# A change to a kernel

A Trainium2 kernel in Tile. Each change is traced through the code before it is run; then its result is given, and at the end why.

## The inputs

From the reference program:

~~~python
D_MODEL = 1024
BATCH = 1
SEQ = 512
DEPTH = 2
DEC_BATCH = 1
DEC_SEQ = 256
PAST_LEN = 128
GRID_W = 64
HEAD_DIM = 64
D_FF = 2752
NORM_EPS = 1e-6
ROPE_THETA = 10000.0
Q_BLOCK = 128
NA_HEADS = 8
NA_WIN_ROWS = 8
NA_WIN_COLS = 16
MLA_HEADS = 8
MLA_Q_RANK = 384
MLA_KV_RANK = 256
MLA_NOPE_DIM = 64
MLA_ROPE_DIM = 32
MLA_V_DIM = 64
GQA_HEADS = 16
GQA_KV_HEADS = 4
N_EVEN = (DEPTH + 1) // 2
N_ODD = DEPTH // 2
NA_WIDTH = NA_HEADS * HEAD_DIM
AB_IN_WIDTH = 3 * NA_WIDTH + MLA_Q_RANK + MLA_KV_RANK + MLA_ROPE_DIM
AB_OUT_WIDTH = NA_WIDTH + MLA_HEADS * MLA_V_DIM
C_OUT_WIDTH = GQA_HEADS * HEAD_DIM
C_IN_WIDTH = C_OUT_WIDTH + 2 * GQA_KV_HEADS * HEAD_DIM
kernel_name = "hybrid_grid_encoder_na_mla_gqa"
_drawn_inputs = setup_inputs
def setup_inputs(seed: int = 0) -> dict:
    key = jax.random.key(seed)
    ks = jax.random.split(key, 24)
    def dense(k, shape, fan_in):
        return jax.random.normal(k, shape, jnp.float32) * (fan_in ** -0.5)
    def gain(k, shape):
        return 1.0 + 0.02 * jax.random.normal(k, shape, jnp.float32)
    return {
        "x_prompt": jax.random.normal(ks[0], (BATCH, SEQ, D_MODEL), jnp.float32),
        "x_sample": jax.random.normal(ks[1], (DEC_BATCH, DEC_SEQ, D_MODEL), jnp.float32),
        "norm_ffn1": gain(ks[2], (DEPTH, D_MODEL)),
        "ffn1_wg": dense(ks[3], (DEPTH, D_MODEL, D_FF), D_MODEL),
        "ffn1_wu": dense(ks[4], (DEPTH, D_MODEL, D_FF), D_MODEL),
        "ffn1_wd": dense(ks[5], (DEPTH, D_FF, D_MODEL), D_FF),
        "norm_mix": gain(ks[6], (DEPTH, D_MODEL)),
        "ab_w_in": dense(ks[7], (N_EVEN, D_MODEL, AB_IN_WIDTH), D_MODEL),
        "ab_na_bias": 0.02 * jax.random.normal(ks[8], (N_EVEN, NA_HEADS, 2 * NA_WIN_ROWS - 1, 2 * NA_WIN_COLS - 1), jnp.float32),
        "ab_q_norm": gain(ks[9], (N_EVEN, MLA_Q_RANK)),
        "ab_w_uq": dense(ks[10], (N_EVEN, MLA_Q_RANK, MLA_HEADS * (MLA_NOPE_DIM + MLA_ROPE_DIM)), MLA_Q_RANK),
        "ab_kv_norm": gain(ks[11], (N_EVEN, MLA_KV_RANK)),
        "ab_w_ukv": dense(ks[12], (N_EVEN, MLA_KV_RANK, MLA_HEADS * (MLA_NOPE_DIM + MLA_V_DIM)), MLA_KV_RANK),
        "ab_w_out": dense(ks[13], (N_EVEN, AB_OUT_WIDTH, D_MODEL), AB_OUT_WIDTH),
        "c_w_in": dense(ks[14], (N_ODD, D_MODEL, C_IN_WIDTH), D_MODEL),
        "c_q_norm": gain(ks[15], (N_ODD, HEAD_DIM)),
        "c_k_norm": gain(ks[16], (N_ODD, HEAD_DIM)),
        "c_w_out": dense(ks[17], (N_ODD, C_OUT_WIDTH, D_MODEL), C_OUT_WIDTH),
        "norm_ffn2": gain(ks[18], (DEPTH, D_MODEL)),
        "ffn2_wg": dense(ks[19], (DEPTH, D_MODEL, D_FF), D_MODEL),
        "ffn2_wu": dense(ks[20], (DEPTH, D_MODEL, D_FF), D_MODEL),
        "ffn2_wd": dense(ks[21], (DEPTH, D_FF, D_MODEL), D_FF),
        "final_norm": gain(ks[22], (D_MODEL,)),
    }
def setup_inputs(seed=0):
    import zlib
    import numpy as np
    out = dict(_drawn_inputs(seed))
    spreads = {}
    factors = {'norm_ffn1': 4.479,
     'norm_mix': 8.0,
     'ab_na_bias': 8.0,
     'ab_q_norm': 8.0,
     'ab_kv_norm': 8.0,
     'c_q_norm': 8.0,
     'c_k_norm': 8.0,
     'norm_ffn2': 5.111,
     'final_norm': 2.825}
    for name, (base, spread) in spreads.items():
        noise = np.random.default_rng([zlib.crc32(name.encode()), seed]).standard_normal(out[name].shape)
        drawn = base * np.exp(spread * noise) if base else spread * noise
        out[name] = __import__('jax').numpy.asarray(drawn.astype(out[name].dtype))
    for name, factor in factors.items():
        out[name] = (out[name] * factor).astype(out[name].dtype)
    return out
~~~

## The kernel

This version passes the check below. Parts that the changes do not touch are left out, as marked.

~~~python
from collections import deque
from contextlib import ExitStack
import numpy as np
import concourse.bass as bass
import concourse.tile as tile
from concourse import mybir
from concourse.masks import make_identity
F32 = mybir.dt.float32
F32R = mybir.dt.float32r
AF = mybir.ActivationFunctionType
ALU = mybir.AluOpType
AX = mybir.AxisListType
E = mybir.EngineType
NOSYNC = mybir.DependencyInfo(mybir.DependencyClass.NoSync, mybir.DependencyReason.DATA)
P = 128
D = 1024
KT = D // P
DFF = 2752
NP_, NS = 512, 256
T = NP_ + NS
TT = T // P
PR, SR, GW = NP_ // 64, NS // 64, 64
EPS = 1e-6
HD = 64
NAH, MH, GH, GKV = 8, 8, 16, 4
# ... lines 26 to 28 left out
TH = T // 2
HALVES = (slice(0, TH), slice(TH, T))
# ... lines 31 to 45 left out
class Weights:
    def __init__(self, k, pool, tag, bufs):
        self.k, self.pool, self.tag, self.bufs = k, pool, tag, bufs
        self.todo, self.raw, self.ready = deque(), deque(), []
# ... lines 50 to 52 left out
    def entry(self, load, prepare):
        self.todo.append((load, prepare))
    def fetch(self, n):
        while len(self.raw) < n and len(self.raw) < len(self.todo):
            self.raw.append(self.todo[len(self.raw)][0]())
    def push(self, i, phases=9):
        while self.todo and len(self.ready) <= i:
            self.fetch(1)
            self.ready.append([0, self.todo.popleft()[1](self.raw.popleft()), None])
        if len(self.ready) <= i:
            return
        r = self.ready[i]
        while r[0] < phases:
            if not hasattr(r[1], "send"):
                r[0], r[2] = 9, r[1]
                break
            try:
                next(r[1])
                r[0] += 1
            except StopIteration as e:
                r[0], r[2] = 9, e.value
# ... lines 74 to 76 left out
    def get(self, ahead=0):
        self.prefetch(1 + ahead)
        return self.ready.pop(0)[2]
class Filler:
    def __init__(self, gen):
        self.gen, self.done, self.credit, self.over = gen, set(), 0.0, False
    def step(self):
# ... lines 84 to 103 left out
class Kernel:
    def __init__(self, tc, ctx, I):
        self.tc, self.nc, self.ctx, self.I = tc, tc.nc, ctx, I
        nc = self.nc
        self.const = ctx.enter_context(tc.tile_pool(name="const", bufs=1))
        self.dram = ctx.enter_context(tc.tile_pool(name="dram", bufs=1, space=bass.MemoryType.DRAM))
# ... lines 110 to 122 left out
        self.wp = ctx.enter_context(tc.tile_pool(name="w", bufs=3))
        self.gu = Weights(self, self.wp, "gu", 4)
        self.side = "right"
        self.anchor = None
        self.hpool = self.xpool = None
    def pool(self, name, bufs=1, side="left", **kw):
        return self.tc.tile_pool(name=name, bufs=bufs, side=side, reuse_waits="tile", **kw)
    def psum_pool(self, name, bufs=1):
        return self.tc.tile_pool(name=name, bufs=bufs, space=bass.MemoryType.PSUM, reuse_waits="tile")
    def other(self):
        return "left" if self.side == "right" else "right"
    def load_weight(self, parts, rows, n):
        raw = self.wp.tile([P, 1024], F32, tag="raw", name="raw")
        for view, src in parts(raw):
# ... lines 137 to 172 left out
        self.xp = p
# ... lines 174 to 179 left out
    def load_x(self, src, psum, stage, gain):
        nc = self.nc
        raws, g = [], None
        for i in range(TT):
# ... lines 184 to 186 left out
            if i == 0:
                g = gain()
            if i in (1, 3):
                self.gu.fetch(i // 2 + 1)
        for i, raw in enumerate(raws):
            c = slice(i * P, (i + 1) * P)
            for half in range(2):
                ps = psum.tile([P, 512], F32, tag="ps", name="ps")
# ... lines 195 to 205 left out
                self.norm_half(0, psum.tile([P, 512], F32, tag="ps", name="ps"), g)
                self.gu.prefetch(2)
        self.rstd(self.ms, 3, TT)
        for q in (1, 0):
            for j in range(KT):
                self.spill(j, q)
        return g
    def raw_stats(self, stage, raw, i):
        if i == 0:
            self.ms = self.const.tile([P, TT], F32, tag="ms", name="ms", bufs=2)
        sq = stage.tile([P, D], F32, name="xsq")
        self.nc.scalar.activation(out=sq, in_=raw, func=AF.Square, accum_out=self.ms[:, i:i + 1])
    def rstd(self, ms, a=0, b=TT, src=None):
        nc = self.nc
        nc.vector.tensor_scalar(out=ms[:, a:b], in0=ms[:, a:b] if src is None else src, scalar1=1.0 / D, scalar2=EPS, op0=ALU.mult, op1=ALU.add)
        nc.gpsimd.tensor_tensor(out=self.rc[:, a:b], in0=ms[:, a:b], in1=self.expo[:, a:b], op=ALU.pow)
    def spread(self, j, gain, q):
        nc = self.nc
        x, h, l = (t[:, j, HALVES[q]] for t in (self.x, self.h, self.l))
        nc.scalar.activation(out=h, in_=x, func=AF.Copy, scale=gain[:, j:j + 1])
        nc.vector.scalar_tensor_tensor(out=l, in0=x, scalar=gain[:, j:j + 1], in1=f32(h), op0=ALU.mult, op1=ALU.subtract)
        self.square(j, q)
    def square(self, j, q):
        nc = self.nc
        c = HALVES[q]
        if j == 0:
            nc.scalar.activation(out=self.ss[:, c], in_=self.x[:, j, c], func=AF.Square)
        else:
            sq = self.xp.tile([P, TH], F32, tag="sq", name="sq", bufs=2)
# ... lines 235 to 241 stand in the diff
    def norm_parts(self, q, ps, gain):
        nc = self.nc
        rr = self.rstd_rows(q, ps)
        x = self.xn[q]
# ... lines 246 to 248 left out
        yield
        for j in range(KT):
            nc.vector.scalar_tensor_tensor(out=x[:, j], in0=self.x[:, j, HALVES[q]], scalar=gain[:, j:j + 1], in1=rr,
                                           op0=ALU.mult, op1=ALU.mult)
            if j % 2:
# ... lines 254 to 256 left out
                pairs.append((hi, lo, x[:, j - 1:j + 1]))
                if len(pairs) > 1:
                    low(*pairs.pop(0))
                    yield
        low(*pairs[0])
    def rstd_cols(self, ps, tiles=range(TT), exact=True):
        nc = self.nc
        a, b = tiles[0], tiles[-1] + 1
        if exact:
            sh = self.xp.tile([P, T], F32R, tag="sq", name="ssh", bufs=2)
            sl = self.xp.tile([P, T], F32R, tag="sq", name="ssl", bufs=2)
# ... lines 268 to 276 left out
        ms = self.const.tile([P, TT], F32, tag="ms", name="ms", bufs=2)
        self.rstd(ms, a, b, ps[:, :2 * TT].rearrange("p (t two) -> p t two", two=2)[:, a:b, 0])
    def rstd_rows(self, q, ps):
        nc = self.nc
        n = TT // 2
# ... lines 282 to 287 left out
        for m, r in enumerate((rh, rl)):
            d = self.xp.tile([P, n, P], F32R, tag="sq", name="diag", bufs=2)
            nc.vector.tensor_tensor(out=d, in0=ident, in1=f32(r).rearrange("p (t o) -> p t o", o=1).broadcast_to([P, n, P]), op=ALU.mult)
            nc.tensor.matmul(ps[:, :TH], self.onesr, d.rearrange("p t c -> p (t c)"), start=m == 0, stop=m == 1)
        return ps[:, :TH]
    def gains(self, name, row):
        g = self.const.tile([P, KT], F32, name=f"g_{name}_{row}")
# ... lines 295 to 297 left out
    NS = 20
    OPS = {1: "b11", 2: "b21", 3: "b22", 4: "t4", 5: "t1", 6: "t2", 7: "t3"}
    def split_high(self, raw, pool=None, tag="gu", bufs=4, n=1024):
# ... lines 301 to 305 left out
    def plan_ffn(self, n, wg, wu, wd):
        nf = DFF // P
        F = self.F[n] = Obj()
        cols = lambda w, t: w.rearrange("(k p) f -> p k f", p=P)[:, :, t * P:(t + 1) * P]
        def both(raw, ws=(wg, wu)):
            r = raw.rearrange("p (k s c) -> p k s c", k=KT, s=2)
            return [(r[:, :, s, :], w.rearrange("(k p) f -> p k f", p=P)[:, :, nf * P:]) for s, w in enumerate(ws)]
        whole = lambda src: lambda raw: [(raw.rearrange("p (k c) -> p k c", k=KT), src)]
# ... lines 314 to 318 left out
        F.tq = [self.dram.tile([7, P, 2, TH], F32, name=f"tq{n}_{q}") for q in range(self.NS // 4)]
        F.rest = [self.dram.tile([P, T], F32, name=f"rest{n}_{q}") for q in range(2)]
        F.wd, F.U = wd, {}
        F.ahead = self.NS // 4 - (n == 0)
        for i in self.DOWN:
            if i == 0:
                self.plan_rest(wd)
                continue
            for q in range(self.NS // 4):
# ... lines 328 to 342 stand in the diff
        c = 4 * q + b - 1
        src = F.wd[:self.NS * P].rearrange("(t p) d -> p t d", p=P)[:, c:c + 3:2, 512 * (a - 1):512 * a]
        self.nc.sync.dma_start(out=tile.rearrange("p (m c) -> p m c", m=2), in_=src)
        return tile
    def plan_down(self, F, i, q):
        tt = self.nc.vector.tensor_tensor
        new = lambda: self.wp.tile([P, 1024], F32, tag="raw", name="raw")
        block = lambda a, b: lambda: self.load_block(new(), F, q, a, b)
# ... lines 351 to 354 left out
        def first():
            F.A[q] = self.load_block(new(), F, q, 1, 1)
            return F.A[q]
        def unit(pick, out=None, a=None, b=None, op=ALU.subtract):
            def gen(raw):
                t = lambda n: raw if n == "raw" else getattr(F, n)[q]
                if out:
                    tt(out=t(out), in0=t(a), in1=t(b), op=op)
                yield
                u = self.split_high(t(pick))
                yield
                self.split_low(t(pick), u)
                return u
            return gen
        self.gu.entry(*{
            1: lambda: (first if q < self.RAW else lambda: stash("A", 1, 1), unit("raw")),
            4: lambda: (lambda: stash("C", 2, 2), unit("C")),
            5: lambda: (block(2, 1), unit("C", "C", "raw", "C", ALU.add)),
            6: lambda: (lambda: None, unit("C", "C", "C", "A")),
            7: lambda: (block(2, 1), unit("raw", "raw", "A", "raw")),
            2: lambda: (block(1, 2), unit("raw", "A", "raw", "C")),
            3: lambda: (lambda: None, unit("A")),
# ... lines 377 to 381 left out
    def mm3h(self, out, wh, wl, xh, xl, start, stop, more=False):
        nc = self.nc
        pairs = [(wh, xh), (wh, xl)] + ([(wl, xh)] if wl is not None else [])
# ... lines 385 to 387 left out
    def ffn(self, n, gain, kind, done, after, final, jobs):
        F = self.F[n]
        other = self.other()
        with ExitStack() as ctx:
            ctx.enter_context(self.tc.manual_schedule(engines={E.PE, E.DVE, E.Activation, E.SP}))
            F.ring = ring = ctx.enter_context(self.pool("ring", side=other))
            F.early = ctx.enter_context(self.pool("early", side=other))
            F.A, F.C = {}, {}
            self.tu = Weights(self, ring, "t", 2)
            self.plan_acts(F, ring)
            with ExitStack() as cb:
                p = cb.enter_context(self.pool("combb", side=other))
                for m in ("b22", "t1", "t2", "t3"):
# ... lines 401 to 421 stand in the diff
            U[t, "a"] = self.split_high(g)
        elif n == 1:
            self.split_low(g, U[t, "a"])
        elif n == 2:
            U[t, "d"] = self.split_high(u[:, H:], F.evac, "gd", 2, H) if t else self.split_high(u[:, H:], n=H)
        elif n == 3:
            self.split_low(u[:, H:], U[t, "d"])
        elif n == 4:
            tt(out=u[:, H:], in0=u[:, :H], in1=u[:, H:], op=ALU.add)
        elif n == 5:
            sub(u[:, :H], g[:, :H], u[:, :H])
        elif n == 6:
            sub(g[:, :H], u[:, H:], g[:, :H])
        elif n == 7:
            sub(g[:, H:], g[:, H:], g[:, :H])
        elif n == 8:
            U[t, "c"] = self.split_high(g)
        elif n == 9:
            self.split_low(g, U[t, "c"])
        elif n == 10:
# ... lines 442 to 448 stand in the diff
        comb = self.comb
        lo, hi = slice(0, KT // 2), slice(KT // 2, KT)
        us = [self.gu.get(2 - i) for i in range(3)]
        H = 512
        tt = nc.vector.tensor_tensor
        U = F.U
        slab = lambda n: F.ring.tile([P, 2, TH], F32, tag="r", name=n, bufs=9)
        def unit(q, i, ks=range(KT), ps=None):
            wh, wl = us[i]
            ps = ps or psum()
            for k in ks:
                w = slice(k * P, (k + 1) * P)
                bh, bl = (t[:, k % 4] for t in comb[f"b{k // 4 + 1}{q + 1}"])
                self.mm3h(ps[:, :TH], wh[:, w], wl[:, w], bh, bl, k == 0, k == KT - 1)
            return ps
        def evict(q, pss, part):
            if part == 0:
                pss.append(slab("rg"))
                nc.scalar.activation(out=pss[3][:, 0], in_=pss[0][:, :TH], func=AF.Silu)
                nc.scalar.activation(out=pss[3][:64, 1], in_=pss[2][:64, :TH], func=AF.Silu)
                return
            g = pss[3]
            if part == 1:
                pss.append(cpool.tile([P, TH], F32, tag=("u2", "p5")[q], name="ru", bufs=1))
                nc.vector.tensor_copy(out=pss[4][64:], in_=pss[2][64:, :TH])
                nc.scalar.copy(out=pss[4][:64], in_=pss[4][64:])
                tt(out=g[:, 0], in0=pss[1][:, :TH], in1=g[:, 0], op=ALU.mult)
                nc.sync.dma_start(out=F.rest[0][:, HALVES[q]], in_=g[:, 0])
            else:
                tt(out=g[:64, 1], in0=g[:64, 1], in1=pss[4][:64], op=ALU.mult)
                nc.sync.dma_start(out=F.rest[1][:64, HALVES[q]], in_=g[:64, 1])
# ... lines 480 to 483 left out
        prep0 = lambda *ns: [self.prep(F, 0, n) for n in ns]
        st = psum()
        ps0 = [unit(0, 0)]
        if self.has_rc:
# ... lines 488 to 499 stand in the diff
        prep0(1)
        high("t1", b(1, 1))
        sub(b(1, 2), b(2, 2), b(1, 2))
        evict(0, ps0, 0)
# ... lines 504 to 510 left out
        evict(0, ps0, 1)
        low("t1", b(1, 1))
        prep0(10)
        def front(n):
            if n == 0:
                prep0(11)
                low("t3", b(1, 2))
                evict(0, ps0, 2)
                evict(1, ps1, 0)
            elif n == 1:
                evict(1, ps1, 1)
                sub(b(2, 1), b(2, 1), b(2, 2))
                comb["t4"] = [cpool.tile([P, KT // 2, TH], F32R, tag=f"bt{q}", name=f"t4{q}") for q in "hl"]
                evict(1, ps1, 2)
                high("t4", b(2, 1))
            elif n == 2:
# ... lines 527 to 533 stand in the diff
            for k in range(KT // 2):
                w = slice(o + k * P, o + (k + 1) * P)
                self.mm3h(ps[:, :TH], wh[:, w], wl[:, w], bh[:, k], bl[:, k], first and k == 0, k == KT // 2 - 1, not first)
        def copy(ps, name):
            c = cpool.tile([P, TH], F32, tag=name, name=name, bufs=1)
            nc.scalar.copy(out=c, in_=ps[:, :TH])
            return c
        acts = {}
        def act_up(t, y, g):
            acts[t] = act = slab("act")
            tt(out=act[:, 0], in0=y[:, :TH], in1=g[:, 0], op=ALU.mult)
# ... lines 545 to 564 left out
        def prep(t, *ns):
            for n in ns:
                if t < self.NS:
                    self.prep(F, t, n)
                    if t == self.NS - 1 and n == 0:
                        self.gu.fetch(2)
                elif n == 0:
                    self.gu.fetch(F.ahead)
                    self.tu.fetch(3)
# ... lines 574 to 580 stand in the diff
                if t:
                    act_up(t - 1, *last[:2])
                    act_gate(t - 1, *last[1:][::-1])
                    prep(t, 9, 10)
                g = slab("g")
                product(1, U[t, "a"], 0, y)
                a1 = copy(y, "a1")
                if t:
                    prep(t, 11)
                else:
                    front(0)
                sums(t - 1, 0)
                product(2, U[t, "a"], H, bb)
# ... lines 594 to 630 stand in the diff
            for n in range(4):
                sums(t, n)
    TROW = {1: 0, 2: 1, 3: 2, 5: 3, 6: 4, 7: 5, 4: 6}
    def plan_acts(self, F, ring):
        nc = self.nc
        tu = self.tu
        def load(src, n):
            t = ring.tile([P, T], F32, tag="r", name="traw", bufs=9)
            if n == T:
                nc.sync.dma_start(out=t.rearrange("p (m c) -> p m c", m=2), in_=src)
            elif n > 0:
                nc.sync.dma_start(out=t[:, :n], in_=src)
            else:
                for a in (0, 64):
                    nc.sync.dma_start(out=t[a:a + 64, :-n], in_=src)
            return t
        def split(t, n):
# ... lines 648 to 650 left out
            yield
# ... lines 652 to 654 left out
        for i in self.DOWN + (0,):
            if i == 0:
                c = HALVES[rests]
                rests += 1
                tu.entry(lambda c=c: load(F.rest[0][:, c], TH), lambda t: split(t, TH))
                tu.entry(lambda c=c: load(F.rest[1][:64, c], -TH), lambda t: split(t, TH))
            else:
# ... lines 662 to 673 stand in the diff
            for r, c in {1: [(0, 0)], 4: [(1, 0)], 5: [(1, 1), (0, 1)]}.get(i, []):
                if q < 4:
                    nc.sync.dma_start(out=x[:, 4 * r + q, HALVES[c]], in_=self.xscr[4 * r + q][:, HALVES[c]])
        def add(ps, js, c, w=TH, per=512):
            n = len(js)
            v = ps.rearrange("p (b c) -> p b c", c=per)[:, :n, :w]
            xs = x[:, js[0]:js[0] + n, c]
# ... lines 681 to 694 stand in the diff
                ahead(0)
                reload(i, q)
                if i == 1 and q < self.RAW:
                    a = F.stash.tile([P, 1024], F32, name=f"A{q}")
                    nc.scalar.copy(out=a, in_=F.A[q])
                    F.A[q] = a
                for j in range(4):
                    out = banks[j // 2][:, j % 2 * 512:j % 2 * 512 + TH]
                    for m in range(2):
                        w, c = slice(512 * m + P * j, 512 * m + P * j + P), slice(TH * m, TH * m + TH)
                        self.mm3h(out, wh[:, w], wl[:, w], th[:, c], tl[:, c], first and q + m == 0, q + m == NQ, not first)
                    if j % 2:
                        if q + 1 == NQ:
                            for r, c in self.ADDS[i]:
# ... lines 709 to 718 stand in the diff
                    c = slice(i * P - TH, i * P - TH + P)
                    for j in range(KT):
                        w, o = slice(j * P, (j + 1) * P), ps[:, j * P:(j + 1) * P]
                        self.mm3h(o, wh[:, w], wl[:, w], ah[:, c], al[:, c], True, False)
                        self.mm3h(o, sh[:, w], None, bh[:, c], bl[:, c], False, True)
                    add(ps, range(KT), slice(i * P, (i + 1) * P), P, P)
# ... lines 725 to 738 stand in the diff
                    tu.push(0)
                elif j0 == 4:
                    gu.push(1)
                    gu.push(2, 2)
                if done is not None:
# ... lines 744 to 750 stand in the diff
                continue
# ... lines 752 to 767 stand in the diff
        p = ctx.enter_context(self.pool("fin", side=self.side))
        gb = p.tile([P, D], F32, name="gb")
        nc.sync.dma_start(out=gb, in_=self.I["final_norm"].rearrange("(o d) -> o d", o=1).broadcast_to([P, D]))
        ms = p.tile([P, TT], F32, name="fms")
        def leave(i, ps):
            for j in range(KT):
                nc.tensor.transpose(ps[:, j * P:(j + 1) * P], self.x[:, j, i * P:(i + 1) * P], self.ident)
            y = p.tile([P, D], F32, tag="y", name="y", bufs=3)
            sq = p.tile([P, D], F32, tag="ysq", name="ysq", bufs=2)
            nc.scalar.activation(out=sq, in_=ps, func=AF.Square, accum_out=ms[:, i:i + 1])
# ... lines 778 to 783 left out
    def plan_cols(self, w, segs):
        n = sum(b - a for a, b in segs)
        wv = w.rearrange("(k p) f -> p k f", p=P)
        for half in range(2):
            def parts(raw, half=half):
                r = raw[:, :4 * n].rearrange("p (k c) -> p k c", k=4)
                out, o = [], 0
                for a, b in segs:
                    out.append((r[:, :, o:o + b - a], wv[:, 4 * half:4 * half + 4, a:b]))
                    o += b - a
                return out
            self.gu.plan(parts, P, 4 * n)
    def proj(self, i, us, n, out, k0=0, k1=KT):
        nc = self.nc
        s = slice(i * P, (i + 1) * P)
        for k in range(k0, k1):
# ... lines 800 to 802 left out
            if k == k0 and self.anchor is not None:
                self.tc.add_manual_dep(m.ins, self.anchor.name, NOSYNC, reason="projections between the steps of attention")
            nc.tensor.matmul(out, self.h[:, k, s], wl[:, c], start=False, stop=False)
            nc.tensor.matmul(out, self.l[:, k, s], wh[:, c], start=False, stop=k == KT - 1)
    def tq_bank(self):
        if self.tq_tag is None:
            return self.apsum.tile([P, 512], F32, tag="a", name="tq", bufs=4)
        return self.pj.tile([P, 512], F32, tag=self.tq_tag, name="tq", bufs=1)
    def room(self, need, cap):
        while self.held + need > cap:
            v = self.run_later(-1)
            if isinstance(v, tuple):
                self.fill.done.add(v[1])
# ... lines 816 to 871 left out
    def attention(self, heads, fill, rate, poll, lead=6, pbufs=9, late=False, start_fill=1400):
        nc = self.nc
        pool = self.ap_
        of = pool.tile([P, T], F32, name="of")
        S = [(i, n) for i, h in enumerate(heads) for n in range(h.ns)]
# ... lines 877 to 904 left out
        def s_step():
# ... lines 906 to 919 left out
            src = ps
            if bias is not None:
                for a, b, bt in bias:
                    nc.vector.tensor_tensor(out=pt[:, a:b], in0=ps[:, a:b], in1=bt, op=ALU.add)
                src = pt
# ... lines 925 to 962 left out
        def v_step():
# ... lines 964 to 975 left out
            if n == 0:
                leave(h, outs.pop((i, "s")), [(NP_, 0, NS)])
            if n == h.ns - 1:
                leave(h, outs.pop((i, "p")), [(64, 0, NP_ - 64), (0, NP_ - 64, 64)] if h.rotated else [(0, 0, NP_)])
                poll(h.slot)
            return cost
        def leave(h, o, moves):
# ... lines 983 to 986 left out
            for dst, src, w in moves:
                c, sc = slice(dst, dst + w), slice(src, src + w)
# ... lines 989 to 1010 left out
                c += v_step()
            fill.advance(c * rate)
            poll(None)
# ... lines 1014 to 1030 stand in the diff
            a, m, pad = (0, 31, 0) if o else (7, 16, (w - 31) // 2)
            tv = t[:, o:o + w * rows].rearrange("q (c k) -> q c k", k=rows)
            nc.scalar.copy(out=tv[:, pad + a:pad + a + m], in_=rv[:, a:a + m])
            d = self.dram.tile([rows, NAH, ln, w * rows], F32, name=f"nbd_{name}{w}")
# ... lines 1035 to 1046 stand in the diff
        for m, name in enumerate(("c_q_norm", "c_k_norm")):
            self.after_product(nc.sync.dma_start(out=g[:, m], in_=self.I[name].broadcast_to([P, HD])))
        yield
        nc.vector.tensor_scalar(out=g[:, 0], in0=g[:, 0], scalar1=0.125, scalar2=None, op0=ALU.mult)
        nc.vector.tensor_copy(out=gs[:, :, 0], in_=g)
        nc.vector.tensor_copy(out=gs[:, :, 1, :H2], in_=g[:, :, H2:])
        nc.vector.tensor_copy(out=gs[:, :, 1, H2:], in_=g[:, :, :H2])
        for m, o in enumerate((out, tab)):
            nc.gpsimd.tensor_tensor(out=o, in0=tab, in1=gs[:, m].rearrange("p (o s) d -> p o s d", o=1)
                                    .broadcast_to([P, TT, 2, HD]), op=ALU.mult)
            nc.sync.dma_start(out=self.tabd[:, m], in_=o)
    def after_product(self, op):
        self.tc.add_manual_dep(op.ins, self.last_mm.name, NOSYNC, reason="no haste")
    def load_bias(self, head):
        nc = self.nc
        b = self.bias[head % 2]
        def win(d, rows, width, total, shift, lanes, n):
            base = d[0, head]
            return bass.AP(base.tensor, base.offset + shift * rows,
                           [[(width - 1) * rows, lanes], [NAH * total * width * rows, rows], [1, n]])
        p, pe, s, se = self.nb
        for out, src in ((b[:, 0], win(p, PR, BP, 16, 31 - 8, 16, 256)),
# ... lines 1069 to 1074 left out
            with nc.allow_non_contiguous_dma(reason="windows of the bias table"):
                nc.sync.dma_start(out=out, in_=src)
        return b
    def post_v(self, g):
        def post(pair, v):
            nc = self.nc
            if pair == 0:
                self.nav[g] = self.dram.tile([P, 4, TT, 2 * HD], F32, name=f"nav{g}")
# ... lines 1083 to 1133 left out
    def latent_chunks(self, M):
        nc = self.nc
        for c in range(2):
            us = [self.gu.get() for _ in range(3)]
            for i in range(TT):
# ... lines 1139 to 1158 left out
                done = [(i, ps)]
                if first:
# ... lines 1161 to 1164 left out
                    done = start + done
# ... lines 1166 to 1186 left out
    def split_v(self, hi, lo, i, v):
        nc = self.nc
        src = v.rearrange("p (a d) -> p a d", d=HD)
# ... lines 1190 to 1255 left out
    def out_operand(self, fill, order, bufs, bounce=True):
        nc = self.nc
        self.ot = ExitStack()
        S = Obj()
        S.pool, S.done, S.todo, S.split, S.late, S.polls = None, set(), list(order), deque(), deque(), 0
# ... lines 1261 to 1272 left out
        def split(tail=False):
            _, k, t = S.split.popleft()
# ... lines 1275 to 1317 left out
    def mixer_ab(self):
        nc = self.nc
        k = self
        side = self.other()
        self.nav, self.naq, self.qks = {}, {}, 0
        self.lq, self.clock, self.flip, self.held, self.spare_banks = deque(), 0, 0, 0, False
# ... lines 1324 to 1378 left out
    def open_mla(self, M, ctx, side):
# ... lines 1380 to 1394 left out
        def prep(i):
            c = self.cat[:, i]
            cn = mp.tile([P, QR + KVR], F32, tag="cn", name="cn", bufs=1)
            s = mp.tile([P, 4], F32, tag="cs", name="cs", bufs=3)
            nc.scalar.activation(out=cn[:, :QR], in_=c[:, :QR], func=AF.Square, accum_out=s[:, 0:1])
            nc.scalar.activation(out=cn[:, QR:], in_=c[:, QR:QR + KVR], func=AF.Square, accum_out=s[:, 1:2])
            nc.vector.tensor_scalar(out=s[:, 0:1], in0=s[:, 0:1], scalar1=1.0 / QR, scalar2=EPS, op0=ALU.mult, op1=ALU.add)
            nc.vector.tensor_scalar(out=s[:, 1:2], in0=s[:, 1:2], scalar1=1.0 / KVR, scalar2=EPS, op0=ALU.mult, op1=ALU.add)
            nc.gpsimd.tensor_tensor(out=s[:, 2:4], in0=s[:, 0:2], in1=self.expo[:, 0:2], op=ALU.pow)
            nc.gpsimd.tensor_scalar(out=s[:, 2:3], in0=s[:, 2:3], scalar1=float(MD ** -0.5), scalar2=1.0, op0=ALU.mult, op1=ALU.mult)
            for m, (a, b) in enumerate(((0, QR), (QR, QR + KVR))):
                nc.vector.scalar_tensor_tensor(out=c[:, a:b], in0=c[:, a:b], scalar=s[:, 2 + m:3 + m], in1=gb[:, a:b],
                                               op0=ALU.mult, op1=ALU.mult)
            x = c[:, QR + KVR:]
            r = mp.tile([P, 2, ROPE], F32, tag="krt", name="krt", bufs=2)
            self.rotate(r[:, 0], r[:, 1], x, rope[:, i, 0], rope[:, i, 1], H2)
            nc.vector.tensor_tensor(out=r[:, 0], in0=r[:, 0], in1=r[:, 1], op=ALU.add)
            nc.vector.tensor_copy(out=kr[:, i, 0], in_=r[:, 0])
            nc.vector.tensor_tensor(out=kr[:, i, 1], in0=r[:, 0], in1=f32(kr[:, i, 0]), op=ALU.subtract)
            def transposes():
                tok = slice(i * P, (i + 1) * P)
                for a, b in ((0, NQ), (NQ, NQ + NKV)):
                    ps = gps.tile([P, 512], F32, tag="gt", name="gc", bufs=2)
                    for m in range(a, b):
                        nc.tensor.transpose(ps[:, (m - a) * P:(m - a + 1) * P], c[:, m * P:(m + 1) * P], self.ident)
                    pv = ps.rearrange("p (m t) -> p m t", t=P)[:, :b - a]
                    nc.scalar.copy(out=cth[:, a:b, tok], in_=pv)
                    nc.vector.tensor_tensor(out=ctl[:, a:b, tok], in0=pv, in1=f32(cth[:, a:b, tok]), op=ALU.subtract)
                    yield 330
            self.later(transposes())
        M.prep = prep
# ... lines 1426 to 1521 left out
    def mixer_gqa(self):
        nc = self.nc
        k = self
        side = self.other()
        self.lq, self.clock, self.flip, self.held, self.spare_banks = deque(), 0, 0, 0, True
        H2 = HD // 2
        order = list(range(KT))
        with ExitStack() as ps, ExitStack() as ctx:
            self.pj = ps.enter_context(self.psum_pool("pj"))
            S = Obj()
            S.wait = deque()
            def setup():
# ... lines 1534 to 1540 left out
                S.tab = gp.tile([P, 2, TT, 2, HD], F32, name="tab")
# ... lines 1542 to 1549 left out
            def post_qk(c):
                isk = c is None
                m = 1 if isk else 0
                def post(pair, v):
# ... lines 1554 to 1568 left out
                    S.wait.append(lambda: rope(pair, x, r))
                    if len(S.wait) > 1:
                        S.wait.popleft()()
                def rope(pair, x, r):
# ... lines 1573 to 1584 left out
                    if isk:
                        hls = []
                        for t in range(2):
                            hl = gp.tile([P, 4, 4, HD], F32R, tag="hl", name="hlk", bufs=2)
                            src = a[:, t].rearrange("p h (o d) -> p h o d", o=1).broadcast_to([P, 4, 2, HD])
# ... lines 1590 to 1666 left out
    def plan_out(self, w):
        for j in range(KT):
            self.gu.plan(lambda raw, j=j: [(raw.rearrange("p (k c) -> p k c", k=KT),
                         w.rearrange("(k p) f -> p k f", p=P)[:, :, j * P:(j + 1) * P])], P, 1024)
    def out_proj(self, order):
        nc = self.nc
        self.side = self.other()
        self.open_next("f")
        with self.psum_pool("ops", 4) as psp:
            new = lambda: psp.tile([P, 1024], F32, tag="ps", name="ps")
            for j in range(KT):
                nc.sync.dma_start(out=self.x[:, j], in_=self.xscr[j])
            def part(ps, u, ks):
                for k in ks:
                    c = slice(k * P, (k + 1) * P)
                    for q in range(2):
                        self.mm3h(ps[:, 512 * q:512 * q + TH], u[0][:, c], u[1][:, c], self.o[:, k, 1, HALVES[q]],
                                  self.o[:, k, 0, HALVES[q]], k == order[0], k == order[-1])
            def add(j, q, ps):
                c = HALVES[q]
                nc.vector.tensor_tensor(out=self.x[:, j, c], in0=ps, in1=self.x[:, j, c], op=ALU.add)
                self.done(j, q)
            for js in ([0, 1, 2], [3]):
                us = [self.gu.get(1) for _ in js]
                pss = [new() for _ in js]
                if len(js) > 1:
                    for u, ps in zip(us, pss):
                        part(ps, u, order[:-1])
                    for u, ps in zip(us, pss):
                        part(ps, u, order[-1:])
                else:
                    part(pss[0], us[0], order)
                for j, ps in zip(js, pss):
                    for q in range(2):
                        add(j, q, ps[:, 512 * q:512 * q + TH])
            js = range(4, KT)
            us = [self.gu.get(len(js) - 1 - i) for i in range(len(js))]
            for q in range(2):
                for j, u in zip(js, us):
                    ps = new()
                    for k in order:
                        c = slice(k * P, (k + 1) * P)
                        self.mm3h(ps[:, :TH], u[0][:, c], u[1][:, c], self.o[:, k, 1, HALVES[q]], self.o[:, k, 0, HALVES[q]],
# ... lines 1710 to 1717 stand in the diff
def network(tc, I, O, stages):
    with ExitStack() as ctx:
        k = Kernel(tc, ctx, I)
        k.F = {}
        for n, (kind, name, l) in enumerate(stages):
            if kind == "f":
                k.plan_ffn(n, I[name + "_wg"][l], I[name + "_wu"][l], I[name + "_wd"][l])
            elif kind == "ab":
# ... lines 1726 to 1728 left out
                k.plan_gqa(I["c_w_in"][0])
                k.plan_out(I["c_w_out"][0])
        k.oscr = [k.dram.tile([P, 2, T], F32, name=f"oscr{i}") for i in range(KT)]
        k.xscr = [k.dram.tile([P, T], F32, name=f"xscr{i}") for i in range(KT)]
# ... lines 1733 to 1740 stand in the diff
            return f if stages[n][0] == "f" else mixer
# ... lines 1742 to 1755 stand in the diff
            per = P // rows
            return dram[0].rearrange("(r c) d -> c r d", r=rows)[t * per:(t + 1) * per]
        def final(i):
            return view(O["y_prompt"], NP_, i) if i < NP_ // P else view(O["y_sample"], NS, i - NP_ // P)
        def first(i):
            return view(I["x_prompt"], NP_, i) if i < NP_ // P else view(I["x_sample"], NS, i - NP_ // P)
        with k.psum_pool("lps", 4) as psp, k.pool("load", side=k.other()) as stage:
            g = lambda kind, name, l: k.gains("norm_" + name if kind == "f" else "norm_mix", l)
            with tc.manual_schedule(engines={E.PE, E.DVE, E.Activation}):
                gain = [k.load_x(first, psp, stage, lambda: g(*stages[0]))]
            gain += [g(*s) for s in stages[1:]]
            k.gu.fetch(2)
        k.nb, jobs = [], []
        if any(s[0] == "ab" for s in stages):
            jobs += [lambda m: k.bias_tables(0, m), lambda m: k.bias_tables(1, m)]
        if any(s[0] == "c" for s in stages):
            jobs += [k.rope_tables]
        k.has_rc = True
        for n, (kind, name, l) in enumerate(stages):
            last = n + 1 == len(stages)
            k.done = None if last else done_for(n + 1)
            k.after = None if last else after_for(n + 1)
            if kind == "f":
                k.ffn(n, gain[n], "final" if last else stages[n + 1][0], k.done, k.after, final if last else None, jobs)
                jobs = []
            elif kind == "ab":
# ... lines 1782 to 1796 left out
    arrays, I, O = {}, {}, {}
# ... lines 1798 to 1801 left out
        I[name] = nc.dram_tensor(f"in_{name}_dram", a.shape, mybir.dt.from_np(a.dtype), kind="ExternalInput").ap()
# ... lines 1803 to 1808 left out
~~~

## The check

Each version is built for the chip and then run in the instruction-level simulator with its race detector on. The run must end, and the outputs must be finite and agree with the reference within bounds. A version can fail by a data race, a semaphore race, a deadlock, NaN or inf, wrong values, a read of memory that it has not written, or a refusal by the build. The simulator fills memory that was never written with NaN and refuses most reads of bytes that still belong to an earlier tile. Tile gives a tile its slot at its first write; tiles of one tag take their slots in the order in which the code first writes them, while other ready work may be reordered; a deadlock over slots is found when the kernel is built. The race detector takes semaphore waits and drains, with what follows from them, as order. Queue order serves between TensorE's matmuls and transposes, except in the row-tile case below; on another engine it does not order a compute instruction's write after an earlier compute instruction's read, whatever the distance. It also counts as data races, when nothing orders them, two engines on one PSUM bank and 32-partition quadrant, reads included; two matmuls from different row tiles of one tiling mode into one bank and quadrant; and two Pool instructions in which different Q7 cores both read or both write the same 16 partitions, the cores being counted from each operand's start partition. A wait on an engine's compute instruction covers its earlier compute instructions. Most reads of SBUF or PSUM bytes last written under another tensor's name are refused, padding included.

## Change 1, to the kernel above

~~~diff
--- before.py
+++ after.py
@@ -235,7 +235,7 @@
             nc.scalar.activation(out=sq, in_=self.x[:, j, c], func=AF.Square)
             nc.vector.tensor_tensor(out=self.ss[:, c], in0=self.ss[:, c], in1=sq, op=ALU.add)
     def spill(self, j, q):
-        self.nc.sync.dma_start(out=self.xscr[j][:, HALVES[q]], in_=self.x[:, j, HALVES[q]])
+        self.nc.scalar.dma_start(out=self.xscr[j][:, HALVES[q]], in_=self.x[:, j, HALVES[q]])
     def norm_half(self, q, ps, gain):
         for _ in self.norm_parts(q, ps, gain):
             pass
@@ -328,15 +328,19 @@
                 self.plan_down(F, i, q)
         self.plan_rest(wd)
     def plan_up(self, F, t, views):
+        def load_u():
+            u = F.evac.tile([P, 1024], F32, tag="rawu", name="rawu", bufs=2)
+            for view, src in views[1](u):
+                self.nc.sync.dma_start(out=view, in_=src)
+            return u
         def load():
             g = self.load_weight(views[0], P, 1024)
             if t == 0:
                 return g, self.load_weight(views[1], P, 1024)
-            u = F.evac.tile([P, 1024], F32, tag="rawu", name="rawu", bufs=2)
-            for view, src in views[1](u):
-                self.nc.sync.dma_start(out=view, in_=src)
-            return g, u
+            return g, load_u() if t > 1 else None
         self.gu.entry(load, lambda raw: raw)
+        if t == 1:
+            self.gu.entry(load_u, lambda raw: raw)
     DOWN = (1, 4, 5, 6, 7, 2, 0, 3)
     RAW = 3
     def load_block(self, tile, F, q, a, b):
@@ -401,21 +405,22 @@
                     self.comb[m] = [p.tile([P, KT // 2, TH], F32R, name=f"{m}{q}") for q in "hl"]
                 self.comb["b12"] = [p.tile([P, KT // 2, TH], F32R, tag=f"bt{q}", name=f"b12{q}") for q in "hl"]
                 psp = cb.enter_context(self.psum_pool("fps", 8))
-                self.ffn_up(F, p, psp, gain)
+                self.ffn_up(F, p, psp, gain, jobs)
             self.hpool.close()
             if kind == "final":
                 self.open_x()
                 final = self.open_final(ctx, final)
             else:
                 self.open_next(kind)
-            self.ffn_down(F, ctx, done, after, final, jobs)
+            self.ffn_down(F, ctx, done, after, final)
     def prep(self, F, t, n):
         tt = self.nc.vector.tensor_tensor
         H = 512
         U = F.U
         if n == 0:
             U[t] = self.gu.get()
-            self.gu.fetch(1 if t else 0)
+            if t > 1:
+                self.gu.fetch(1)
         g, u = U[t]
         sub = lambda out, a, b: tt(out=out, in0=a, in1=b, op=ALU.subtract)
         if n == 0:
@@ -442,7 +447,7 @@
             U[t, "b"] = self.split_high(u)
         else:
             self.split_low(u, U[t, "b"])
-    def ffn_up(self, F, cpool, psp, gain):
+    def ffn_up(self, F, cpool, psp, gain, jobs):
         nc = self.nc
         x = self.xn
         psum = lambda: psp.tile([P, 512], F32, tag="ps", name="ps")
@@ -488,12 +493,11 @@
             self.norm_half(1, st, gain)
             ps0 += [unit(0, 1), unit(0, 2)]
         else:
-            ps = unit(0, 1, range(2))
             self.rstd_cols(st, range(TT // 2, TT), exact=False)
-            ps0.append(unit(0, 1, range(2, KT), ps))
-            ps = unit(0, 2, range(1))
+            ps = unit(0, 1, range(KT - 1))
             self.norm_half(1, st, gain)
-            ps0.append(unit(0, 2, range(1, KT), ps))
+            ps0.append(unit(0, 1, range(KT - 1, KT), ps))
+            ps0.append(unit(0, 2))
         ps1 = [unit(1, i) for i in range(3)]
         prep0(0)
         sub(b(1, 1), b(1, 2), b(1, 1))
@@ -527,7 +531,7 @@
                 low("t4", b(2, 1))
                 self.xpool.close()
                 F.evac = cx.enter_context(self.pool("evac", side=self.side))
-                self.gu.fetch(1)
+                F.U[1] = U[1][0], self.gu.get()
         def product(i, unit, o, ps, first=True):
             wh, wl = unit
             bh, bl = comb[self.OPS[i]]
@@ -574,7 +578,7 @@
                 elif n in (3, 7):
                     self.gu.push(n // 7)
                     self.tu.push(n // 7)
-        last = None
+        last = running = None
         with ExitStack() as cx:
             for t in range(self.NS):
                 y, bb, c = psum(), psum(), psum()
@@ -594,37 +598,42 @@
                 tt(out=g[:, 0], in0=bb[:, :TH], in1=a1, op=ALU.add)
                 if t:
                     prep(t + 1, 0, 1, 2)
-                else:
-                    front(1)
                 sums(t - 1, 1)
                 product(6, U[t, "c"], 0, y, False)
                 u2 = copy(y, "u2")
                 if t:
                     prep(t + 1, 3, 4)
-                else:
-                    front(2)
                 sums(t - 1, 2)
                 product(5, U[t, "b"], H, c)
                 p5 = copy(c, "p5")
                 if t:
                     prep(t + 1, 5, 6)
                 else:
-                    prep(1, 0, 1, 2, 3)
+                    front(1)
                 sums(t - 1, 3)
                 product(7, U[t, "b"], 0, y, False)
                 tt(out=p5, in0=y[:, :TH], in1=p5, op=ALU.add)
                 if t:
                     prep(t + 1, 7)
                 else:
-                    prep(1, 4, 5, 6, 7)
+                    prep(1, 0, 1)
+                    front(2)
                 product(3, U[t, "c"], H, c, False)
                 if t:
                     prep(t + 1, 8)
+                else:
+                    prep(1, 2, 3, 4, 5, 6, 7)
                 tt(out=g[:, 1], in0=c[:, :TH], in1=u2, op=ALU.add)
                 nc.scalar.activation(out=g, in_=g, func=AF.Silu)
                 product(4, U[t, "d"], 0, y, False)
                 if not t:
                     prep(1, 8)
+                if jobs and t > 2:
+                    if running is None:
+                        running = jobs[0](F.evac)
+                    if next(running, True):
+                        running = None
+                        jobs.pop(0)
                 last = y, g, p5
             act_up(t, *last[:2])
             act_gate(t, *last[1:][::-1])
@@ -662,12 +671,11 @@
                 for q in range(self.NS // 4):
                     tu.entry(lambda i=i, q=q: load(F.tq[q][self.TROW[i]], T), lambda t: split(t, T))
     ADDS = {1: [(0, 0)], 4: [(1, 0)], 5: [(1, 1), (0, 1)], 2: [(0, 0)], 6: [(0, 1)], 7: [(1, 1), (1, 0)], 3: [(0, 1)]}
-    def ffn_down(self, F, ctx, done, after, final, jobs):
+    def ffn_down(self, F, ctx, done, after, final):
         nc = self.nc
         gu, tu, x = self.gu, self.tu, self.x
         NQ = self.NS // 4
         F.stash = ctx.enter_context(self.pool("stash", side=self.other()))
-        misc = ctx.enter_context(self.pool("misc", side=self.other())).tile([P, T], F32, name="misc") if jobs else None
         psp = ctx.enter_context(self.psum_pool("dps", 2))
         new = lambda tag: psp.tile([P, 1024], F32, tag=tag, name=tag)
         def reload(i, q):
@@ -681,14 +689,15 @@
             nc.vector.scalar_tensor_tensor(out=xs, in0=v, scalar=0.5, in1=xs, op0=ALU.mult, op1=ALU.add)
         def ahead(part):
             if part == 0:
-                tu.push(0, 1)
+                tu.push(0)
                 gu.push(1, 2)
                 gu.push(2, 2)
-                tu.push(0)
                 tu.fetch(2)
                 gu.fetch(1)
             else:
                 gu.push(1)
+                tu.push(0)
+                tu.push(1, 1)
         def product(i, banks, first):
             for q in range(NQ):
                 (wh, wl), (th, tl) = gu.get(), tu.get()
@@ -709,10 +718,14 @@
                                 add(banks[j // 2], [4 * r + j - 1, 4 * r + j], HALVES[c])
                         if j == 1:
                             ahead(1)
-                yield q
+                            yield 2 * q
+                yield 2 * q + 1
         def rest(q):
             (wh, wl), (sh, _) = gu.get(), gu.get()
             (ah, al), (bh, bl) = tu.get(), tu.get()
+            if q == 0:
+                tu.fetch(3)
+            gu.fetch(1)
             if q and final is not None:
                 for i in range(TT // 2, TT):
                     ps = new("x")
@@ -725,14 +738,14 @@
                     final(i, new("y"))
                 return
             for j0 in range(0, KT, 2):
-                ps = new("x")
+                ps = new("yyxx"[j0 // 2] if q == 0 else "xxyy"[j0 // 2])
                 for j in (j0, j0 + 1):
                     w, o = slice(j * P, (j + 1) * P), ps[:, (j - j0) * 512:(j - j0) * 512 + TH]
                     self.mm3h(o, wh[:, w], wl[:, w], ah[:, :TH], al[:, :TH], True, False)
                     self.mm3h(o, sh[:, w], None, bh[:, :TH], bl[:, :TH], False, True)
                 add(ps, (j0, j0 + 1), HALVES[q])
                 if q and j0 == 2 and after is not None:
-                    after(9, None)
+                    after(10, None)
                 if j0 == 0:
                     gu.push(0)
                     gu.push(1, 2)
@@ -744,7 +757,6 @@
                     done(j0, q)
                     done(j0 + 1, q)
         chain = [new("y") for _ in range(2)]
-        running = None
         for i in self.DOWN:
             if i == 0:
                 rest(0)
@@ -752,16 +764,11 @@
             banks = chain if i in (1, 6, 7) else [new("y" if i == 3 else "x") for _ in range(2)]
             for q in product(i, banks, i not in (6, 7)):
                 if i == 3:
-                    if final is not None and q > 0 and q < 4:
-                        final(q - 1, new("x"))
+                    if final is not None:
+                        if q in (3, 5, 7):
+                            final((q - 3) // 2, new("x"))
                     elif after is not None:
                         after(q, lambda: new("x"))
-                elif jobs and q % 2 == 0:
-                    if running is None:
-                        running = jobs[0](misc)
-                    if next(running, True):
-                        running = None
-                        jobs.pop(0)
         rest(1)
     def open_final(self, ctx, out):
         nc = self.nc
@@ -1014,17 +1021,17 @@
         while vq:
             v_step()
             poll(None)
-    def bias_tables(self, n, misc):
+    def bias_tables(self, n, pool):
         nc = self.nc
         name, rows, width, lanes = (("p", PR, BP, 16), ("s", SR, BS, 32))[n]
         cells = 31 * rows
-        raw = misc[:rows * NAH, :cells]
+        raw = pool.tile([P, T], F32, tag="misc", name="misc", bufs=1)[:rows * NAH, :cells]
         for r in range(rows):
             d = nc.sync.dma_start(out=raw[r * NAH:(r + 1) * NAH],
                                   in_=self.I["ab_na_bias"][0][:, 7 - r:7 - r + rows].rearrange("h a c -> h (a c)"))
             self.after_product(d)
         rv = raw.rearrange("q (a c) -> q c a", a=rows)
-        t = self.xp.tile([P, T], F32, tag="sq", name="nb", bufs=2)[:rows * NAH]
+        t = pool.tile([P, T], F32, tag="tab", name="nb", bufs=2)[:rows * NAH]
         self.after_product(nc.gpsimd.memset(t[:, :width * rows], NEG))
         yield
         for w, ln, o in ((width, lanes, 0), (31, 8, width * rows)):
@@ -1035,12 +1042,13 @@
             nc.sync.dma_start(out=d.rearrange("r h l x -> (r h) l x"),
                               in_=t[:, o:o + w * rows].rearrange("q (o x) -> q o x", o=1).broadcast_to([rows * NAH, ln, w * rows]))
             self.nb.append(d)
-    def rope_tables(self, misc):
+    def rope_tables(self, pool):
         nc = self.nc
         H2 = HD // 2
         self.tabd = self.dram.tile([P, 2, TT, 2, HD], F32, name="tabd")
-        tab, out = (self.xp.tile([P, T], F32, tag="sq", name="tab", bufs=2).rearrange("p (t s d) -> p t s d", t=TT, s=2)
+        tab, out = (pool.tile([P, T], F32, tag="tab", name="tab", bufs=2).rearrange("p (t s d) -> p t s d", t=TT, s=2)
                     for _ in range(2))
+        misc = pool.tile([P, T], F32, tag="misc", name="misc", bufs=1)
         g = misc[:, :2 * HD].rearrange("p (m d) -> p m d", m=2)
         gs = misc[:, 2 * HD:6 * HD].rearrange("p (m s d) -> p m s d", m=2, s=2)
         self.after_product(nc.sync.dma_start(out=tab, in_=self.I["rope_c"]))
@@ -1710,8 +1718,9 @@
                                   k == order[0], k == order[-1])
                     add(j, q, ps[:, :TH])
                     if q:
-                        self.after(j - 4, new)
-            self.after(9, new)
+                        for step in ((0, 1, 2), (3, 4), (5, 6), (7, 9))[j - 4]:
+                            self.after(step, new)
+            self.after(10, new)
         self.ot.close()
 class Obj:
     pass
@@ -1733,8 +1742,8 @@
         k.open_next("f", True)
         def done_for(n):
             def f(j, q):
+                k.square(j, q)
                 k.spill(j, q)
-                k.square(j, q)
             def mixer(j, q):
                 k.spread(j, gain[n], q)
                 k.spill(j, q)
@@ -1742,14 +1751,16 @@
         def after_for(n):
             parts = []
             def f(step, psum):
-                if step == 0:
+                if step == 2:
                     k.rstd_cols(psum(), range(TT // 2), exact=False)
-                elif step == 1:
+                elif step == 4:
                     parts.append(k.norm_parts(0, psum(), gain[n]))
-                for p in parts:
-                    for _ in p:
-                        if step < 9:
-                            break
+                    next(parts[0])
+                elif step in (5, 7, 9):
+                    next(parts[0])
+                elif step == 10:
+                    for _ in parts[0]:
+                        pass
             return f if stages[n][0] == "f" else None
         def view(dram, n, t):
             rows = n // GW
~~~

### Trace

1. Hunks in order.
- `spill`: the store of `self.x` to `xscr` moves from the `sync` queue to the `scalar` queue.
- `plan_up`: for t == 1 the `u` load becomes its own `gu` entry, tag "rawu", 2 bufs.
- `ffn`: `jobs` passes to `ffn_up`; `prep` fetches only for t > 1.
- `ffn_up` without `has_rc`: the split of `unit(0, 1)` and `unit(0, 2)` around the norm moves.
- `front(2)`: the fetch becomes `F.U[1] = U[1][0], self.gu.get()`.
- t = 0 trip: `front(1)` moves from before product 6 to after product 5; `front(2)` moves from before product 5 to after product 7; preps of t = 1 shift.
- Jobs now run at t > 2 in `F.evac`, tags "misc" (1 buf) and "tab" (2 bufs).
- `ffn_down`: misc pool gone, push order changed, a yield after each j pair, `tu.fetch(3)` and `gu.fetch(1)` in `rest`, tags "yyxx"/"xxyy".
- `out_proj`, `done_for`, `after_for`: step numbers and the order of square and spill.

2. Spill. `self.nc.scalar.dma_start(out=self.xscr[j]...)` reads SBUF and writes DRAM with no cast. The Trainium skill's DMA page gives plain copies to SP or ACT, so the engine is legal. The later reads of `xscr` go through dependencies that Tile tracks per tile, whichever queue issued the store.

3. The split load. For t == 1 `load` returns `(g, None)`. Does something read `None`? `prep(1, 0, 1)` touches only g: `split_high(g)`, then `split_low(g, ...)`. `front(2)` then opens `F.evac` and stores the pair with the tile from `load_u`. n = 2 first reads `u[:, H:]`, and the new order is `prep(1, 0, 1)`, `front(2)`, product 3, `prep(1, 2, 3, 4, 5, 6, 7)`. So u is set before its first reader, and `F.evac` exists before `load_u` runs, provided nothing fetches that entry earlier. The old fetch at t = 1 is gone, and `get()` with ahead 0 takes one entry. For t = 2, `get` at trip 1 loads g2 and u2 late, then u3 is fetched; two "rawu" slots hold u1 and u2, and u3 takes u1's slot once it is released, as before.

4. Tags of the t = 0 trip, where the two `front` calls moved. What do they allocate?
- `front(0)`: `evict(0, ps0, 2)` reads `pss[4]` (tag "u2"), then `evict(1, ps1, 0)` allocates slab "rg".
- `front(1)`: `evict(1, ps1, 1)` runs `cpool.tile([P, TH], F32, tag=("u2", "p5")[q], name="ru", bufs=1)` with q = 1, hence tag "p5", one slot. Its first write is `nc.vector.tensor_copy(out=pss[4][64:], in_=pss[2][64:, :TH])`. `evict(1, ps1, 2)` reads it last, also in `front(1)`.
- `copy(c, "p5")`: `cpool.tile([P, TH], F32, tag=name, name=name, bufs=1)`, the same pool and tag, one slot, first written by `nc.scalar.copy`.

5. Order before the change at t = 0: `front(1)` (ru written, read, finished), product 6, `u2 = copy(y, "u2")`, `front(2)`, product 5, `p5 = copy(c, "p5")`. The single "p5" slot passed from ru to p5 after ru's last read.

6. Order after the change at t = 0:
- product 6; `u2 = copy(y, "u2")`. Tag "u2" was left by `evict(0, ps0, 2)` in `front(0)`, so this one closes.
- product 5; `p5 = copy(c, "p5")`: p5 takes the only slot.
- `front(1)`: the Vector `tensor_copy` into ru needs the "p5" slot.
- product 7; `tt(out=p5, in0=y[:, :TH], in1=p5, op=ALU.add)`: Vector reads and writes p5.
- `last = y, g, p5`; at t = 1 `act_gate(t - 1, *last[1:][::-1])` receives p5.

7. Can ru get its slot another way? Release of p5 depends on all of its accessors, and the `tt(out=p5...)` stands after `front(1)` in code. `manual_schedule(engines={E.PE, E.DVE, E.Activation, E.SP})` covers both sides: the `tensor_copy` into ru and the `tt` on p5 are both Vector instructions kept in written order. The `tensor_copy` waits for p5's release; that release waits for a `tt` queued behind it. Could ru be written first instead? Tiles of one tag are first written in code order, and p5's copy precedes ru's. Could the tag have a second slot? Both calls name `bufs=1`. Could q be 0? `evict(1, ps1, 1)` passes q = 1. The cycle therefore closes on Vector at the first FFN, first trip. No branch avoids it: `t` is 0 and the `else` is taken.

8. Side check on "bt{q}": t4 is first written in `front(1)`, and its low half is done in `front(2)`, before product 4. Products 6, 5, 7 and 3 use t2, t1, t3 and b22, so moving t4 later starves none of them. `xpool.close()` comes after the last read of `b(2, 1)`. PSUM: st, ps0 (3) and ps1 (3) fill seven of eight banks, y takes the eighth; bb and c reuse st's and ps0's, whose readers end in `front(0)`. Holding ps1 longer costs no bank before trip 1.

9. Jobs. The first of three jobs starts at t = 3; `bias_tables` takes "misc" and "tab", `rope_tables` takes two "tab" and one "misc". `F.evac` is open from t = 0. Every new SBUF tile is allocated in the same open pool, and the previous job's tiles are finished when the next one allocates. The order of writes in `rope_tables` is `tab`, then `g`, as shown.

10. `ffn_down`. `product` now yields 2q and 2q + 1; with NQ = 5, `final` is called at 3, 5 and 7 with i = 0, 1, 2, covering three token tiles. `after_for` creates its generator at step 4, after `rstd_cols` at step 2, and drains it at 10. In `out_proj` the steps 0 to 9 then 10 match. In `rest(0)`, "yyxx" uses y banks while the y chain tiles may be live; chain is used by 1, 6 and 7, and 0 comes after 7 in `DOWN`, so the chain is complete.

11. Weighing: the deadlock over tag "p5" is certain on every schedule and is found while the kernel is built, before any race or value could appear. The other places close or come later. The forecast is a deadlock in the first `ffn_up`.

Verdict before the run: it deadlocks (chance of passing: 3 in 100).

### Result

The version deadlocked.

~~~text
DeadlockException: Deadlock detected!
Tile ru_627 (needed by I-628, InstTensorCopy from kernel.py::478) is waiting for a slot of tag 'p5' of pool 'combb' (bufs=1); all of that tag's slots are held by p5_625.
If the tiles on a line above must be live at the same time, raise bufs= for their tag or give some of them another tag.
  line 1816, in kernel: with tile.TileContext(nc, schedule_with_timeline_sim=True) as tc:
~~~

## Trying a fix

Steps 4 to 7 found it: `ru_627`, needed by I-628, is the `ru` of `front(1)`, and `p5_625` is the `copy(c, "p5")` moved ahead of it. A repair must finish `ru` before that copy; placing `front(1)` after product 5 keeps its later position.

~~~diff
--- before.py
+++ after.py
@@ -606,9 +606,9 @@
                 sums(t - 1, 2)
                 product(5, U[t, "b"], H, c)
+                if not t:
+                    front(1)
                 p5 = copy(c, "p5")
                 if t:
                     prep(t + 1, 5, 6)
-                else:
-                    front(1)
                 sums(t - 1, 3)
                 product(7, U[t, "b"], 0, y, False)
~~~

In the first trip `ru` is now written and last read before `p5` is first written, so the single slot passes once. Product 5 reads `t1`, not `t4`, and `front(1)` takes no PSUM bank, so bank `c` may wait for its copy. The risks left are faults the deadlock hid: early fetches in left-out lines, and the changed push order in `ffn_down`. They weigh moderately. Chance of passing: 77 in 100.

The patched version passed the check.

The run confirms that `front(1)` ahead of the `p5` copy ends the deadlock, and that no second fault stops the check; the patched version was not run on a chip. The patch cures the fault. It gives up only the deferral past that copy, which now stands behind the Activation work of `front(1)`. The tag line in `evict` is another place to mend, so a repair need not finish `ru` before the copy, as was said before the run. That `front(1)` takes no PSUM bank rested in part on the left-out definition of `high`. The change's other hunks were not tested alone.

## Why change 1 failed

The deciding rule is that tiles of one tag share its `bufs` slots and are first written in code order, while `manual_schedule` with `E.DVE` keeps Vector instructions in written order. The message gives the state of the slot; the written order is read from the code. Before the change, `front(1)` ran before the `p5` of its trip existed, so the slot passed on after the last read of `ru`.

On a chip. The build stops while the instructions are being ordered, so no program exists and nothing reaches a chip.

The trace in hindsight. The forecast was right, by the reported cause; steps 4 to 7 decided it. Two slips stand in it. Step 8 says that the readers of the banks of `ps0` end in `front(0)`, but `evict(0, ps0, 2)` reads only SBUF tiles; the last reads of those banks are in `evict(0, ps0, 1)`, before `front(0)`. That frees them earlier and does no harm. Step 10 says "the steps 0 to 9 then 10 match", but the tuples in `out_proj` are (0, 1, 2), (3, 4), (5, 6), (7, 9), so step 8 is not called. That does no harm, since `f` has no branch for 8. Step 3 rested on left-out lines of `prefetch`. The patched version settles that the moved loads, jobs and store pass the simulator check together, with no fetch added back in `front(2)`.

To carry over. When a block of calls moves later within one trip, list every tile it first writes with its tag and `bufs`, and check that tiles of the same tag first written in the skipped stretch do not hold all of its slots while an accessor of each must come after the block's waiting write, by the kept order of an engine or by data.
